# Reordering of the routing prologue and of the last expert block's transposes: PSUM banks for the row transposes, the token-count arithmetic, the gather and the weight loads

A Trainium2 kernel in raw Bass, reviewed for correctness before it was run.

## The reference

~~~python
import jax, jax.numpy as jnp
from jax import lax
import numpy as np
D_MODEL = 1024
BATCH = 1
SEQ = 256
DEPTH = 2
DEC_BATCH = 1
DEC_SEQ = 64
PAST_LEN = 512
CHUNK = 64
POOL_WINDOWS = (2, 4, 8, 16)
N_POOL_GROUPS = len(POOL_WINDOWS)
POOL_GW = D_MODEL // N_POOL_GROUPS
POOL_BUF = max(POOL_WINDOWS) - 1
WINDOW = 128
N_BACK = WINDOW // CHUNK
HEAD_DIM = 64
N_HEADS = D_MODEL // HEAD_DIM
N_KV_HEADS = 4
GROUP = N_HEADS // N_KV_HEADS
D_FF = 7 * D_MODEL // 2
N_EXPERTS = 8
TOP_K = 2
PLE_DIM = 256
EPS = 1e-6
N_A = DEPTH // 2
N_B = DEPTH - N_A
N_DENSE = (DEPTH + 1) // 2
N_MOE = DEPTH // 2
NEG = -1e30
kernel_name = 'yoco_pool_swa_sink_stream_step'
def _rmsnorm(x, g):
    xf = x.astype(jnp.float32)
    y = xf * lax.rsqrt(jnp.mean(xf * xf, axis=-1, keepdims=True) + EPS)
    return (y * g.astype(jnp.float32)).astype(x.dtype)
def _kv_buf_len():
    return min(N_BACK * CHUNK, PAST_LEN)
def _pool_mixer(h, prev, mask, w_pool, scale):
    b, t, _ = h.shape
    p = prev.shape[1]
    cat = jnp.concatenate([prev.astype(h.dtype), h], axis=1).astype(jnp.float32)
    cs = jnp.pad(jnp.cumsum(cat, axis=1), ((0, 0), (1, 0), (0, 0)))
    cm = jnp.pad(jnp.cumsum(mask.astype(jnp.float32)), (1, 0))
    end = cs[:, p + 1:p + 1 + t]
    cnt_end = cm[p + 1:p + 1 + t]
    means = []
    for gi, w in enumerate(POOL_WINDOWS):
        sl = slice(gi * POOL_GW, (gi + 1) * POOL_GW)
        s = end[:, :, sl] - cs[:, p + 1 - w:p + 1 - w + t, sl]
        c = cnt_end - cm[p + 1 - w:p + 1 - w + t]
        means.append(s / c[None, :, None])
    diff = jnp.stack(means, axis=2) - h.astype(jnp.float32).reshape(b, t, N_POOL_GROUPS, POOL_GW)
    y = jnp.einsum('btgc,gce->btge', diff.astype(h.dtype), w_pool).reshape(b, t, D_MODEL)
    return y * scale
def _sink_softmax(s, sink):
    sink_b = jnp.broadcast_to(sink.astype(jnp.float32), s.shape[:-1] + (1,))
    pr = jax.nn.softmax(jnp.concatenate([s, sink_b], axis=-1), axis=-1)
    return pr[..., :-1]
def _swa_prompt(q, k, v, sink):
    b, s = q.shape[0], q.shape[1]
    nc = s // CHUNK
    pad = ((0, 0), (N_BACK * CHUNK, 0), (0, 0), (0, 0))
    kp = jnp.pad(k, pad).reshape(b, nc + N_BACK, CHUNK, N_KV_HEADS, HEAD_DIM)
    vp = jnp.pad(v, pad).reshape(b, nc + N_BACK, CHUNK, N_KV_HEADS, HEAD_DIM)
    kb = jnp.concatenate([kp[:, j:j + nc] for j in range(N_BACK + 1)], axis=2)
    vb = jnp.concatenate([vp[:, j:j + nc] for j in range(N_BACK + 1)], axis=2)
    key_chunk = jnp.arange(nc)[:, None] - N_BACK + jnp.arange(N_BACK + 1)[None, :]
    valid = jnp.repeat(key_chunk >= 0, CHUNK, axis=1)
    qc = q.reshape(b, nc, CHUNK, N_KV_HEADS, GROUP, HEAD_DIM)
    sc = jnp.einsum('bnqkgd,bnskd->bnkgqs', qc, kb,
                    preferred_element_type=jnp.float32) * (HEAD_DIM ** -0.5)
    sc = jnp.where(valid[None, :, None, None, None, :], sc, NEG)
    pr = _sink_softmax(sc, sink.reshape(N_KV_HEADS, GROUP)[None, None, :, :, None, None])
    o = jnp.einsum('bnkgqs,bnskd->bnqkgd', pr.astype(vb.dtype), vb)
    return o.reshape(b, s, N_HEADS * HEAD_DIM)
def _swa_sample(q, kk, vv, sink):
    b, t = q.shape[0], q.shape[1]
    sc = jnp.einsum('btkgd,bskd->bkgts', q, kk,
                    preferred_element_type=jnp.float32) * (HEAD_DIM ** -0.5)
    pr = _sink_softmax(sc, sink.reshape(N_KV_HEADS, GROUP)[None, :, :, None, None])
    o = jnp.einsum('bkgts,bskd->btkgd', pr.astype(vv.dtype), vv)
    return o.reshape(b, t, N_HEADS * HEAD_DIM)
def _swiglu(h, w1, w3, w2):
    return (jax.nn.silu(h @ w1) * (h @ w3)) @ w2
def _moe(h, w_router, b_router, w1, w3, w2):
    logits = jnp.einsum('btd,de->bte', h, w_router,
                        preferred_element_type=jnp.float32) + b_router.astype(jnp.float32)
    vals, idx = lax.top_k(logits, TOP_K)
    gates = jax.nn.softmax(vals, axis=-1)
    gate_full = jnp.sum(jax.nn.one_hot(idx, N_EXPERTS, dtype=jnp.float32) * gates[..., None], axis=-2)
    y = jnp.zeros_like(h)
    for e in range(N_EXPERTS):
        y = y + gate_full[..., e:e + 1].astype(h.dtype) * _swiglu(h, w1[e], w3[e], w2[e])
    return y
def _trunk(x, p, pool_prev, pool_mask, cache_k, cache_v,
           g_mix, g_ffn, g_ple, g_kv, g_final, w_pool, pool_scale,
           w_q, b_q, w_k, b_k, w_v, b_v, w_o, sinks,
           w1_dense, w3_dense, w2_dense, w_router, b_router, w1_moe, w3_moe, w2_moe,
           w_ple_proj, w_ple_gate):
    prompt = cache_k is None
    b, t, _ = x.shape
    kv_buf = _kv_buf_len()
    new_pool = []
    kk = vv = new_k = new_v = None
    for i in range(DEPTH):
        h = _rmsnorm(x, g_mix[i])
        if i < N_A:
            x = x + _pool_mixer(h, pool_prev[i], pool_mask, w_pool[i], pool_scale[i])
            new_pool.append(jnp.concatenate([pool_prev[i].astype(h.dtype), h], axis=1)[:, -POOL_BUF:])
        else:
            j = i - N_A
            q = (h @ w_q[j] + b_q[j]).reshape(b, t, N_KV_HEADS, GROUP, HEAD_DIM)
            if prompt:
                o = _swa_prompt(q, kk, vv, sinks[j])
            else:
                o = _swa_sample(q, kk, vv, sinks[j])
            x = x + o @ w_o[j]
        h = _rmsnorm(x, g_ffn[i])
        if i % 2 == 0:
            x = x + _swiglu(h, w1_dense[i // 2], w3_dense[i // 2], w2_dense[i // 2])
        else:
            x = x + _moe(h, w_router[i // 2], b_router[i // 2],
                         w1_moe[i // 2], w3_moe[i // 2], w2_moe[i // 2])
        e_ple = p[i].astype(x.dtype) @ w_ple_proj[i]
        gate = jax.nn.sigmoid(_rmsnorm(x, g_ple[i]) @ w_ple_gate[i])
        x = x + gate * e_ple
        if i == N_A - 1:
            kv_in = _rmsnorm(x, g_kv)
            k = (kv_in @ w_k + b_k).reshape(b, t, N_KV_HEADS, HEAD_DIM)
            v = (kv_in @ w_v + b_v).reshape(b, t, N_KV_HEADS, HEAD_DIM)
            if prompt:
                kk, vv = k, v
            else:
                kk = jnp.concatenate([cache_k.astype(k.dtype), k], axis=1)
                vv = jnp.concatenate([cache_v.astype(v.dtype), v], axis=1)
            new_k = kk[:, -kv_buf:]
            new_v = vv[:, -kv_buf:]
    return _rmsnorm(x, g_final), jnp.stack(new_pool, axis=0), new_k, new_v
def setup_inputs(seed: int = 0) -> dict:
    key = jax.random.key(seed)
    ks = iter(jax.random.split(key, 40))
    f32 = jnp.float32
    def nrm(shape, scale=1.0):
        return jax.random.normal(next(ks), shape, f32) * scale
    kv_buf = _kv_buf_len()
    kvw = N_KV_HEADS * HEAD_DIM
    qw = N_HEADS * HEAD_DIM
    return {
        'x_prompt': nrm((BATCH, SEQ, D_MODEL)),
        'x_sample': nrm((DEC_BATCH, DEC_SEQ, D_MODEL)),
        'state_pool': nrm((N_A, DEC_BATCH, POOL_BUF, D_MODEL)),
        'cache_k': nrm((DEC_BATCH, kv_buf, N_KV_HEADS, HEAD_DIM)),
        'cache_v': nrm((DEC_BATCH, kv_buf, N_KV_HEADS, HEAD_DIM)),
        'p_prompt': nrm((DEPTH, BATCH, SEQ, PLE_DIM)),
        'p_sample': nrm((DEPTH, DEC_BATCH, DEC_SEQ, PLE_DIM)),
        'g_mix': 1.0 + nrm((DEPTH, D_MODEL), 0.05),
        'g_ffn': 1.0 + nrm((DEPTH, D_MODEL), 0.05),
        'g_ple': 1.0 + nrm((DEPTH, D_MODEL), 0.05),
        'g_kv': 1.0 + nrm((D_MODEL,), 0.05),
        'g_final': 1.0 + nrm((D_MODEL,), 0.05),
        'w_pool': nrm((N_A, N_POOL_GROUPS, POOL_GW, POOL_GW), POOL_GW ** -0.5),
        'pool_scale': 1.0 + nrm((N_A, D_MODEL), 0.1),
        'w_q': nrm((N_B, D_MODEL, qw), D_MODEL ** -0.5),
        'b_q': nrm((N_B, qw), 0.02),
        'w_k': nrm((D_MODEL, kvw), D_MODEL ** -0.5),
        'b_k': nrm((kvw,), 0.02),
        'w_v': nrm((D_MODEL, kvw), D_MODEL ** -0.5),
        'b_v': nrm((kvw,), 0.02),
        'w_o': nrm((N_B, qw, D_MODEL), qw ** -0.5),
        'sinks': nrm((N_B, N_HEADS), 0.5),
        'w1_dense': nrm((N_DENSE, D_MODEL, D_FF), D_MODEL ** -0.5),
        'w3_dense': nrm((N_DENSE, D_MODEL, D_FF), D_MODEL ** -0.5),
        'w2_dense': nrm((N_DENSE, D_FF, D_MODEL), D_FF ** -0.5),
        'w_router': nrm((N_MOE, D_MODEL, N_EXPERTS), D_MODEL ** -0.5),
        'b_router': nrm((N_MOE, N_EXPERTS), 0.01),
        'w1_moe': nrm((N_MOE, N_EXPERTS, D_MODEL, D_FF), D_MODEL ** -0.5),
        'w3_moe': nrm((N_MOE, N_EXPERTS, D_MODEL, D_FF), D_MODEL ** -0.5),
        'w2_moe': nrm((N_MOE, N_EXPERTS, D_FF, D_MODEL), D_FF ** -0.5),
        'w_ple_proj': nrm((DEPTH, PLE_DIM, D_MODEL), PLE_DIM ** -0.5),
        'w_ple_gate': nrm((DEPTH, D_MODEL, D_MODEL), D_MODEL ** -0.5),
    }
def reference(x_prompt, x_sample, state_pool, cache_k, cache_v, p_prompt, p_sample,
              g_mix, g_ffn, g_ple, g_kv, g_final, w_pool, pool_scale,
              w_q, b_q, w_k, b_k, w_v, b_v, w_o, sinks,
              w1_dense, w3_dense, w2_dense, w_router, b_router, w1_moe, w3_moe, w2_moe,
              w_ple_proj, w_ple_gate):
    weights = (g_mix, g_ffn, g_ple, g_kv, g_final, w_pool, pool_scale,
               w_q, b_q, w_k, b_k, w_v, b_v, w_o, sinks,
               w1_dense, w3_dense, w2_dense, w_router, b_router, w1_moe, w3_moe, w2_moe,
               w_ple_proj, w_ple_gate)
    bp, tp = x_prompt.shape[0], x_prompt.shape[1]
    ts = x_sample.shape[1]
    prev_p = jnp.zeros((N_A, bp, POOL_BUF, D_MODEL), x_prompt.dtype)
    mask_p = jnp.concatenate([jnp.zeros((POOL_BUF,), jnp.float32), jnp.ones((tp,), jnp.float32)])
    y_prompt, pool_p, k_p, v_p = _trunk(x_prompt, p_prompt, prev_p, mask_p, None, None, *weights)
    mask_s = jnp.ones((POOL_BUF + ts,), jnp.float32)
    y_sample, pool_s, k_s, v_s = _trunk(x_sample, p_sample, state_pool, mask_s, cache_k, cache_v, *weights)
    return (y_prompt, y_sample, pool_p, pool_s, k_p, v_p, k_s, v_s)
_drawn_inputs = setup_inputs
def setup_inputs(seed=0):
    import zlib
    import numpy as np
    out = dict(_drawn_inputs(seed))
    spreads = {}
    factors = {'g_ple': 2.957, 'b_q': 8.0, 'b_k': 3.053, 'sinks': 34.518, 'b_router': 4.858, 'b_v': 2.674}
    for name, (base, spread) in spreads.items():
        noise = np.random.default_rng([zlib.crc32(name.encode()), seed]).standard_normal(out[name].shape)
        drawn = base * np.exp(spread * noise) if base else spread * noise
        out[name] = __import__('jax').numpy.asarray(drawn.astype(out[name].dtype))
    for name, factor in factors.items():
        out[name] = (out[name] * factor).astype(out[name].dtype)
    return out
~~~

## The kernel before

This version passed the check below.

Parts that the change does not touch are left out, as marked.

~~~python
import concourse.bass as bass
from concourse import mybir
from contextlib import ExitStack
F32 = mybir.dt.float32
F32R = mybir.dt.float32r
BF16 = mybir.dt.bfloat16
I32 = mybir.dt.int32
U32 = mybir.dt.uint32
ALU = mybir.AluOpType
ACT = mybir.ActivationFunctionType
AX = mybir.AxisListType
P = 128
D, TP, TS = 1024, 256, 64
T = TP + TS
KC = D // P
FF = 3584
FC = FF // P
NE = 8
HIST = 15
PADP, PADS = HIST, HIST + TP + HIST
LCAT = PADS + TS
PLE = 256
NEG = -1e30
EPS = 1e-6
G_MIX0, G_FFN0, G_PLE0, G_KV, G_MIX1, G_FFN1, G_PLE1, G_FIN, POOL_SC, B_Q, B_K, B_V = range(12)
NVEC = 12
UNIT, NRAW, NSPL = 2048, 6, 3
Q_POOL = 0
Q_UP = 1
NUP = FF // 256
Q_DOWN = Q_UP + 2 * NUP
Q_PROJ = Q_DOWN + NUP
Q_GATE = Q_PROJ + 1
Q_K, Q_V = Q_GATE + 4, Q_GATE + 5
Q_Q = Q_V + 1
Q_O = Q_Q + 4
Q_MOE = Q_O + 4
NBK = 7
SEQ = [("g", 0), ("u", 0)]
# ... lines 40 to 42 left out
NU = 2 * len(SEQ)
POS = {s: 2 * n for n, s in enumerate(SEQ)}
QBANK = (0, 2, 6, 4)
PVBANK = (7, 4)
ORD = (0, 2, 3, 4, 1, 5, 6, 7)
assert POS["d", 0] == KC
NSLOT = NU // 2 + 3
assert NU % NRAW == 0 and NU % NSPL == 0 and NRAW % NSPL == 0
RND = NU // NRAW
def build(nc, A):
    ctx = ExitStack()
    with ctx:
        def sb(name, shape, dt=F32):
            return ctx.enter_context(nc.sbuf_tensor("s_" + name, shape, dt))
        def sem(name):
            return ctx.enter_context(nc.semaphore(name))
        PS = ctx.enter_context(nc.psum_tensor("PS", [P, 8, 512], F32))
        raw = sb("raw", [P, NRAW, UNIT])
        Sh, Sl = sb("Sh", [P, NSPL, UNIT], F32R), sb("Sl", [P, NSPL, UNIT], F32R)
        NA = 3072 + 2 * T
        Ah, Al = sb("Ah", [P, NA], F32R), sb("Al", [P, NA], F32R)
        G = sb("G", [P, FC * T])
# ... lines 65 to 101 left out
        rows_dram = nc.dram_tensor("rows_dram", (T, D), F32, kind="Internal").ap()
        cnt = sb("cnt", [1, 4])
        extra = sb("extra", [1, 1], I32)
        PT = sb("PT", [P, T], F32R)
        def view(t, a, n, k=None):
            v = t[:, a:a + n]
            return v if k is None else v.rearrange("p (k n) -> p k n", k=k)
        sq3 = view(sq, 0, KC * T, KC)
        Ah3, Al3 = view(Ah, 0, KC * T, KC), view(Al, 0, KC * T, KC)
        PA = (KC * T, 3072)
# ... lines 112 to 115 left out
        GUOFF = (KC * T, 0, 2 * T)
        sig, gtm, ep3 = view(G, 0, 2 * T, 2), view(G, 2 * T, 2 * T, 2), view(G, 4 * T, KC * T, KC)
        NKEY = TP + 128 + TS
# ... lines 119 to 162 left out
        def _(sp):
            def load(q, src, r=0):
                if q >= NRAW:
                    sp.wait_ge(lo_ready, r * NRAW + (q - NRAW + 1))
                if not isinstance(r, int):
                    sp.sem_inc(slots_freed, 1)
                sp.dma_start(raw[:, q % NRAW, :], src).then_inc(raw_loaded[q % NRAW], 16)
            def trunk(q):
                load(q, A["w_trunk"][q])
            def trunk_at(q, r):
                load(q, A["w_trunk"][bass.ds(r * NRAW + q, 1)].rearrange("a p n -> p (a n)"), r)
            def expert(e, n, r=0):
                load(Q_MOE + n, A["w_moe"][bass.ds(e * NU + n, 1)].rearrange("a p n -> p (a n)"), r)
            xin = A["xT"].rearrange("(k p) t -> p k t", p=P)
            for c in (0, 4):
                sp.dma_start(xT[:, c:c + 4, :], xin[:, c:c + 4, :]).then_inc(x_loaded[c // 4], 16)
            sp.dma_start(vec[:, :, :], A["vec"]).then_inc(vec_loaded, 16)
            for q in range(Q_POOL, Q_UP + 5):
                trunk(q)
            with sp.Fori(0, 3) as i:
                for n in range(5, 11):
                    trunk_at(Q_UP + n, i)
            for q in range(Q_UP + 23, Q_DOWN + 2):
                trunk(q)
            with sp.Fori(0, 2) as i:
                for d in range(2, 8):
                    trunk_at(Q_DOWN + d, i)
            for q in range(Q_PROJ, Q_Q):
                trunk(q)
            sp.wait_ge(pl_ready, 1)
            sp.dma_start(pT[:, :].rearrange("p (k t) -> p k t", k=2), A["pT"][1].rearrange("(k p) t -> p k t", p=P)).then_inc(p_loaded, 16)
            for q in range(Q_Q, Q_MOE):
                trunk(q)
            sp.wait_ge(k_ready, 2)
            sp.wait_ge(v_ready, 2)
            sp.wait_ge(cache_loaded, 32)
            sp.dma_start(A["kT_prompt"].rearrange("(a p) t -> p a t", p=P), kTt[:, :, TP - 128:TP]).then_inc(kv_stored, 16)
            sp.dma_start(A["kT_sample"].rearrange("(a p) t -> p a t", p=P), kTt[:, :, TP + 64:TP + 192]).then_inc(kv_stored, 16)
            sp.dma_start(A["v_prompt"], vv[:, 1, :]).then_inc(kv_stored, 16)
            sp.dma_start(A["v_sample"][0:64], vv[64:128, 3, :]).then_inc(kv_stored, 16)
            sp.dma_start(A["v_sample"][64:128], vv[0:64, 2, :]).then_inc(kv_stored, 16)
            for n in range(NRAW):
                expert(0, n)
            for t in range(3):
                r = TS if t == 2 else P
                sp.wait_ge(hrow_ready, 2 * t + 2)
                sp.dma_start(rows_dram[P * t:P * t + r, :], hrow[0:r, t, :]).then_inc(rows_stored, 16)
            sp.wait_ge(routed, 1)
            m = sp.value_load(extra[0:1, 0:1], min_val=0, max_val=2)
            with sp.Fori(0, m * NE + (NE - 1)) as i:
                for n in range(NRAW, NU):
                    expert(i % NE, n, i * RND)
                for n in range(NRAW):
                    load(Q_MOE + NU + n, A["w_moe"][bass.ds(((i + 1) % NE) * NU + n, 1)].rearrange("a p n -> p (a n)"), i * RND)
            last = m * (NE * RND) + (NE - 1) * RND
            for n in range(NRAW, NU):
                expert(NE - 1, n, last)
            for n in range(5):
                load(Q_MOE + NU + n, A["w_trunk"][Q_MOE + n], last)
            yo = A["yT"].rearrange("(k p) t -> p k t", p=P)
            for c in range(0, KC, 2):
                sp.wait_ge(h_ready, 7 * KC + c + 2)
                sp.dma_start(yo[:, c:c + 2, :], hT[:, c:c + 2, :]).then_inc(y_stored, 16)
            sp.wait_ge(pool_stored, 32)
            sp.wait_ge(kv_stored, 80)
            sp.wait_ge(y_stored, 64)
        NCONST = 16
        @block.gpsimd
        def _(pool):
# ... lines 232 to 240 left out
            pool.wait_ge(consts, 5)
            pool.affine_select(out=ident[:, :], in_=ones[:, :], compare_op=ALU.is_equal, fill=0.0, base=0,
                               pattern=[[-1, P]], channel_multiplier=1).then_inc(consts, 1)
            pool.affine_select(out=tri[:, :], in_=ones[:, :], compare_op=ALU.is_gt, fill=0.0, base=0,
                               pattern=[[1, P]], channel_multiplier=-1).then_inc(consts, 1)
            pool.memset(mask[:, :], 0.0).then_inc(consts, 1)
            pool.memset(valid[:, :, :], 1.0).then_inc(consts, 1)
            pool.memset(onesb[:, :], 1.0).then_inc(consts, 1)
            pool.wait_ge(consts, 10)
            pool.tensor_copy(identb[:, :], ident[:, :]).then_inc(consts, 1)
            pool.tensor_copy(trib[:, :], tri[:, :]).then_inc(consts, 1)
            pool.wait_ge(consts, 12)
# ... lines 253 to 270 left out
            for step, dst in enumerate((sA, sB, sA, sB)):
                if step:
                    pool.wait_ge(sums_ready, step)
                nc.gpsimd.tensor_tensor(dst[:, 6:KC, 2 * n - 1:], src[:, 6:KC, 2 * n - 1:], src[:, 6:KC, n - 1:LCAT - n], ALU.add).then_inc(sums_ready, 1)
                src, n = dst, 2 * n
            lo(1)
# ... lines 277 to 284 left out
            def gather_rows(count):
                pool.wait_ge(ix_ready, count)
                pool.sem_inc(fetch_begun, 1)
                pool.indirect_dma_start(xrow, None, rows_dram, bass.IndirectOffsetOnAxis(ix[:, 0:1], 0)).then_inc(xrow_loaded, 16)
            pool.wait_ge(rows_stored, 48)
            gather_rows(1)
            pool.wait_ge(routed, 1)
            m = pool.value_load(extra[0:1, 0:1], min_val=0, max_val=2)
            with pool.Fori(0, m * NE + NE) as i:
# ... lines 294 to 296 left out
        def _(act):
# ... lines 298 to 302 left out
            def hi(q, r=0):
                act.wait_ge(raw_loaded[q % NRAW], r * 16 + 16 * (q // NRAW + 1))
                if q >= NSPL:
                    act.wait_ge(unit_done, r * NRAW + (q - NSPL + 1))
                nc.scalar.activation(Sh[:, q % NSPL, :], raw[:, q % NRAW, :], ACT.Copy).then_inc(hi_ready, 1)
            tables = [0]
            def table(f):
                tables[0] += 1
                nc.scalar.activation(spare[:, tables[0]:tables[0] + 1], eps[:, :], f)
# ... lines 312 to 318 left out
            def high_h(s, c0=0, c1=KC):
                for c in range(c0, c1):
                    act.wait_ge(h_ready, KC * (s + (s == 5)) + c + 1)
                    nc.scalar.activation(Ah3[:, c, :], hT[:, c, :], ACT.Copy).then_inc(hh_ready, 1)
            act.wait_ge(consts, 2)
            table(ACT.Sqrt)
# ... lines 325 to 338 left out
            def silu(r, b):
                act.wait_ge(unit_done, r * 6 + (Q_UP + 2 * b + 1))
                act.wait_ge(gu_ready, r * 6 + (2 * b + 2))
                for f in range(2):
                    nc.scalar.activation(sg[:, f, :], PS[:, f, 0:T], ACT.Silu).then_inc(silu_done, 1)
            def high_gu(d, src):
                o = GUOFF[d % 3]
                nc.scalar.activation(view(Ah, o, 2 * T), src, ACT.Copy).then_inc(gh_ready, 1)
            with act.Fori(0, 4) as i:
                for j in range(6):
# ... lines 349 to 368 left out
            act.wait_ge(p_loaded, 16)
            nc.scalar.activation(view(Ah, PA[0], 2 * T), pT[:, :], ACT.Copy).then_inc(ph_ready, 1)
            def gate_phase(layer, k, s, q, r, ahead):
                def embedding(n):
                    if n < KC - 1:
                        act.wait_ge(part_done, 7 * (15 + layer) + n + 1)
                    else:
                        act.wait_ge(unit_done, r * NRAW + (q + 1))
                    nc.scalar.activation(ep3[:, ORD[n], :], PS[:, ORD[n], 0:T], ACT.Copy).then_inc(eple_ready, 1)
                if layer:
                    for n in range(4):
# ... lines 380 to 428 left out
            def exps(j):
# ... lines 430 to 434 left out
                for h in range(2):
                    nc.scalar.activation(pp[:, b0 + h, 0:256], PS[:, b0 + h, 0:256], ACT.Exp, scale=0.125,
                                         bias=neg[:, h:h + 1], accum_out=acc[:, h:h + 1])
                    nc.scalar.activation(pp[:, b0 + h, 256:384], PS[:, b0 + h, 256:384], ACT.Exp, scale=0.125,
                                         bias=neg[:, 2 + h:3 + h], accum_out=acc[:, 2 + h:3 + h])
                nc.scalar.activation(psm[:, j % 2, 0:192].rearrange("p (b n) -> p b n", b=2), PS[:, b0:b0 + 2, 384:480], ACT.Exp,
                                     scale=0.125, bias=neg[:, 4:5], accum_out=acc[:, 4:5])
                nc.scalar.activation(st[:, o + 20:o + 25], st[:, o + 10:o + 15], ACT.Exp).then_inc(exp_done, 1)
            def high_o(j):
                act.wait_ge(pv_done, j + 1)
                nc.scalar.activation(Ah3[:, j, :], PS[:, PVBANK[j % 2], 0:T], ACT.Copy).then_inc(oh_ready, 1)
            table(ACT.Exp)
            query(0)
            query(1)
# ... lines 449 to 452 left out
            for j in range(KC):
# ... lines 454 to 457 left out
                for n in range(2):
                    act.wait_ge(pT_done, 2 * j + n + 1)
                    nc.scalar.activation(pTr[:, 2 * (j % 2) + n, :], PS[:, 5 + n, :], ACT.Copy).then_inc(pT_ready, 1)
            high_o(KC - 2)
            high_o(KC - 1)
            table(ACT.Sqrt)
            hi(Q_O + 3)
            for u in range(4):
                squares(4, 2 * u, 2 * u + 2)
                if u < 2:
                    hi(Q_O + u + 4)
            root(4)
            table(ACT.Exp)
            act.wait_ge(small_loaded, 48)
            act.wait_ge(lgT_done, 1)
            nc.scalar.activation(lgT[:, :], PS[0:NE, 0, 0:T], ACT.Identity, bias=br[:, :]).then_inc(lgT_ready, 1)
            act.wait_ge(top_ready, 1)
            nc.scalar.activation(rt[:, :, 1], rt[:, :, 0], ACT.Exp).then_inc(gexp_ready, 1)
            table(ACT.Silu)
            for n in range(6):
                act.wait_ge(hrow_done, n + 1)
                t, half = n // 2, n % 2
                r = TS if t == 2 else P
                nc.scalar.activation(hrow[0:r, t, 512 * half:512 * half + 512], PS[0:r, 2 + n % 4, :], ACT.Copy).then_inc(hrow_ready, 1)
            def high_x(hf, count):
                act.wait_ge(gath_done, count)
                nc.scalar.activation(view(Ah, 512 * hf, 512), PS[:, 1 + 3 * hf, :], ACT.Copy).then_inc(xh_ready, 1)
            hi(Q_O + 6)
            high_x(0, 1)
            high_x(1, 2)
            act.wait_ge(p_loaded, 32)
            nc.scalar.activation(view(Ah, PA[1], 2 * T), pT[:, :], ACT.Copy).then_inc(ph_ready, 1)
            act.wait_ge(routed, 1)
            m = act.value_load(extra[0:1, 0:1], min_val=0, max_val=2)
            with act.Fori(0, m * NE + NE) as i:
                def high_t(b):
                    act.wait_ge(t_done, i * NBK + (b + 1))
                    nc.scalar.activation(view(Ah, 1024 + 512 * (b % 2), 512), PS[:, 0, :], ACT.Copy).then_inc(th_ready, 1)
                for n in range(NU):
                    kind, b = SEQ[n // 2]
                    if n % 2 and kind == "g":
                        act.wait_ge(unit_done, i * NU + (Q_MOE + n + 1))
                        nc.scalar.activation(sgm[:, b % 2, :], PS[:, 2 + 2 * (b % 2), :], ACT.Silu).then_inc(msilu_done, 1)
                    if n % 2 == 0 and kind == "u" and b:
                        high_t(b - 1)
                    if n == NU - 4:
                        high_x(0, i * 2 + 3)
                        high_x(1, i * 2 + 4)
                    if n == NU - 3:
                        high_t(NBK - 1)
                    if n == NU - 1:
                        act.wait_ge(unit_done, i * NU + (Q_MOE + NU))
                        for hf in range(2):
                            nc.scalar.activation(ysh[:, 512 * hf:512 * hf + 512], PS[:, 6 + hf, :], ACT.Copy,
                                                 scale=si[:, 1:2]).then_inc(yh_ready, 1)
                    hi(Q_MOE + n + NSPL, i * RND)
            end = m * (NE * RND) + (NE - 1) * RND
            table(ACT.Sqrt)
            gate_phase(1, 5, 5, Q_MOE + NU, end, False)
        @block.tensor
        def _(pe):
            def mm(out, w, m, start, stop, **kw):
                return nc.tensor.matmul(out, w, m, start=start, stop=stop, **kw)
            def mm3(out, wh, wl, xh, xl, start, stop, **kw):
                mm(out, wh, xh, start, False, **kw)
                mm(out, wh, xl, False, False, **kw)
                return mm(out, wl, xh, False, stop, **kw)
            def unit(q, k, r=0):
                pe.wait_ge(lo_ready, r * NRAW + (q + 1))
                return (s[:, q % NSPL, :].rearrange("p (k n) -> p k n", k=k) for s in (Sh, Sl))
            def dense(out, wh, wl, c, xh, xl, ready=None):
                for k in range(KC):
                    if ready:
# ... lines 531 to 549 left out
            def up_unit(j, r=0):
# ... lines 551 to 558 left out
                last.then_inc(unit_done, 1)
            def chunk_by_chunk(q, banks, s, left=None):
                w = [tuple(unit(q + n, KC)) for n in range(len(banks))]
                for k in range(KC):
# ... lines 563 to 654 left out
            def transposed(j):
                for n in range(2):
# ... lines 657 to 659 left out
                    for blk in range(4):
                        src = psm[:, j % 2, P * n:P * n + P] if blk == 3 else pp[:, 2 * (j % 2) + n, P * blk:P * blk + P]
                        last = nc.tensor.transpose(PS[:, 5 + n, P * blk:P * blk + P], src, ident[:, :])
                    last.then_inc(pT_done, 1)
            def outputs(j):
# ... lines 665 to 685 left out
            for u in range(4):
                wh, wl = unit(Q_O + u, KC)
                if u >= 2:
                    pe.wait_ge(x_ready, 3 * KC + 2 * u - 2)
                for f in range(2):
                    dense(PS[:, 2 * (u % 2) + f, 0:T], wh, wl, f, Ah3, Al3, (ol_ready, 0)).then_inc(unit_done if f else half_done, 1)
            norm(4)
            pe.wait_ge(small_loaded, 48)
            for k in range(KC):
                pe.wait_ge(h_ready, 5 * KC + k + 1)
                last = mm(PS[0:NE, 0, 0:T], wr[:, k, :], hT[:, k, :], k == 0, k == KC - 1)
            last.then_inc(lgT_done, 1)
            def rows(n):
                t, half = n // 2, n % 2
                r = TS if t == 2 else P
                if n >= 4:
                    pe.wait_ge(hrow_ready, n - 3)
                for q in range(4):
                    last = nc.tensor.transpose(PS[0:r, 2 + n % 4, P * q:P * q + P], hT[:, 4 * half + q, P * t:P * t + r], ident[:, :])
                last.then_inc(hrow_done, 1)
            rows(0)
            pe.wait_ge(lgT_ready, 1)
            for t in range(3):
                n = TS if t == 2 else P
                last = nc.tensor.transpose(PS[0:n, 1, NE * t:NE * t + NE], lgT[:, P * t:P * t + n], ident[0:NE, 0:NE])
            last.then_inc(lg_done, 1)
            rows(1)
            rows(2)
            pe.wait_ge(sel_ready, 1)
            for t in range(4):
                for i in range(min(t, 2) + 1):
                    w = trib if i == t else onesb
                    last = mm(PS[:, 1, 8 * t:8 * t + 8], w[:, :], sel[:, i, :], i == 0, i == min(t, 2))
            last.then_inc(pos_done, 1)
            for n in range(3, 6):
                rows(n)
            def gather(count):
                pe.wait_ge(xrow_loaded, count * 16)
                for hf in range(2):
                    for c in range(4):
                        last = nc.tensor.transpose(PS[:, 1 + 3 * hf, P * c:P * c + P], xrow[:, 512 * hf + P * c:512 * hf + P * c + P], ident[:, :])
                    last.then_inc(gath_done, 1)
            def slot_info():
                for t in range(3):
                    last = mm(PS[:, 1, 0:2], Pm[:, t, :], tg[:, t, :], t == 0, t == 2)
                last.then_inc(slots_done, 1)
            pe.wait_ge(P_ready, 1)
            slot_info()
            gather(1)
            def scatter(c, bank=1):
                mm(PS[:, bank, 0:T], ysh[:, P * c:P * c + P], PT[:, :], True, False)
                mm(PS[:, bank, 0:T], ysl[:, P * c:P * c + P], PT[:, :], False, True).then_inc(scat_done, 1)
            pe.wait_ge(routed, 1)
            m = pe.value_load(extra[0:1, 0:1], min_val=0, max_val=2)
            with pe.Fori(0, m * NE + NE) as i:
                def scatter_next(c):
# ... lines 742 to 746 left out
                    scatter(c)
                def up(kind, b, h):
                    n = POS[kind, b] + h
                    bank = 2 + 2 * (b % 2) + (kind == "u")
                    if kind == "g" and b == 0:
                        pe.wait_ge(xl_ready, i * 2 + (h + 1))
                    if kind == "u" and b == 1 and h == 0:
                        pe.wait_ge(si_ready, i + 1)
                    if kind == "g" and b != 1 and h == 0:
                        pe.wait_ge(gum_ready, i * NBK + (b + 1 if b == 0 else b))
                    wh, wl = unit(Q_MOE + n, 4, i * RND)
                    for k in range(4):
# ... lines 759 to 763 left out
                def transposes(b):
                    pe.wait_ge(gum_ready, i * NBK + (b + 2))
                    pe.wait_ge(tl_ready, i * NBK + (b + 1))
                    for q in range(4):
                        last = nc.tensor.transpose(PS[:, 0, P * q:P * q + P], gum[:, b % 2, P * q:P * q + P], ident[:, :])
                    last.then_inc(t_done, 1)
                def down(b, h):
                    if h == 0:
                        pe.wait_ge(tl_ready, i * NBK + (b + 2))
                    wh, wl = unit(Q_MOE + POS["d", b] + h, 2, i * RND)
                    for f in range(2):
                        if (b, h, f) == (0, 0, 1):
                            scatter_next(KC - 1)
                        for hf in range(2):
                            j = 4 * (b % 2) + 2 * h + f
                            last = mm3(PS[:, 6 + hf, :], gth[:, j, :], gtl[:, j, :], wh[:, f, 512 * hf:512 * hf + 512], wl[:, f, 512 * hf:512 * hf + 512],
                                       b == 0 and h == 0 and f == 0, b == NBK - 1 and h == 1 and f == 1)
                    last.then_inc(unit_done, 1)
                for kind, b in SEQ:
                    if kind == "u" and b:
                        transposes(b - 1)
                    if POS[kind, b] == NU - 4:
                        gather(i + 2)
                    for h in range(2):
                        if POS[kind, b] + h == NSLOT:
                            pe.wait_ge(P_ready, i + 2)
                            slot_info()
                        if POS[kind, b] + h == NU - 3:
                            transposes(NBK - 1)
                        if kind == "d":
                            down(b, h)
                        else:
                            up(kind, b, h)
            end = m * (NE * RND) + (NE - 1) * RND
            pe.wait_ge(xl_ready, m * (2 * NE) + (2 * NE + 2))
            embed(1, Q_MOE + NU, end, ORD[:4])
            pe.wait_ge(PT_ready, m * NE + (NE + 1))
            for c in range(KC):
                if c % 4 == 0:
                    pe.wait_ge(yl_ready, m * (2 * NE) + (2 * NE + 1 + c // 4))
                if c == 1:
                    pe.wait_ge(si_ready, m * NE + (NE + 1))
                if c >= 2:
                    pe.wait_ge(y_added, m * (NE * KC) + (NE * KC + c - 1))
                scatter(c, 5 if c % 2 else 1)
            pe.wait_ge(y_added, m * (NE * KC) + (NE * KC + KC))
            gate_phase(1, 5, 5, Q_MOE + NU, end)
        @block.vector
        def _(v):
            links = [0]
            def link(ins):
                links[0] += 1
                ins.then_inc(chain, 1)
# ... lines 817 to 823 left out
            def norm(k):
                v.wait_ge(std_ready, k + 1)
                link(nc.vector.reciprocal(rstd[:, :], std[:, :]))
            def low_h(s, c):
                v.wait_ge(hh_ready, KC * s + c + 1)
                low(Al3[:, c, :], hT[:, c, :], Ah3[:, c, :], hl_ready)
            def scaled(g, s=None, left=False):
                for c in range(KC):
                    if left and c < KC - 1:
# ... lines 833 to 882 left out
            for c in range(KC):
# ... lines 884 to 887 left out
                nc.vector.scalar_tensor_tensor(out=xT[:, c, :], in0=PS[:, 7 - c, 0:T], scalar=vec[:, POOL_SC, c:c + 1],
                                               in1=xT[:, c, :], op0=ALU.mult, op1=ALU.add).then_inc(x_ready, 1)
            norm(1)
            scaled(G_FFN0, 1)
# ... lines 892 to 924 left out
            for c in range(KC):
                if c < KC - 1:
                    v.wait_ge(part_done, 7 * NUP + c + 1)
                else:
                    v.wait_ge(unit_done, Q_PROJ)
                nc.vector.tensor_tensor(xT[:, c, :], xT[:, c, :], PS[:, 7 - c, 0:T], ALU.add).then_inc(x_ready, 1)
            def gate_phase(layer, k, s, g, q, r, ahead):
                norm(k)
# ... lines 933 to 936 left out
                for c in range(KC):
                    v.wait_ge(eple_ready, KC * layer + ORD.index(c) + 1)
                    v.wait_ge(sig_ready, KC * layer + c + 1)
                    link(nc.vector.tensor_tensor(gtm[:, c % 2, :], sig[:, c % 2, :], ep3[:, c, :], ALU.mult))
                    nc.vector.tensor_tensor(xT[:, c, :], xT[:, c, :], gtm[:, c % 2, :], ALU.add).then_inc(x_ready, 1)
                    if c % 2 and c < KC - 1 and (ahead or c == 1):
                        lo(q + 4 + c // 2, r)
# ... lines 944 to 967 left out
            def probabilities(j):
# ... lines 969 to 974 left out
                for h in range(2):
                    nc.vector.tensor_scalar(pp[:, b0 + h, 0:256], pp[:, b0 + h, 0:256], acc[:, h:h + 1], None, ALU.mult)
                    nc.vector.tensor_scalar(pp[:, b0 + h, 256:384], pp[:, b0 + h, 256:384], acc[:, 2 + h:3 + h], None, ALU.mult).then_inc(p_ready, 1)
            def low_o(j):
                v.wait_ge(oh_ready, j + 1)
# ... lines 980 to 993 left out
            for u in range(4):
                for c in (2 * u, 2 * u + 1):
                    if c % 2:
                        v.wait_ge(unit_done, Q_O + u + 1)
                    else:
                        v.wait_ge(half_done, 9 + u)
                    nc.vector.tensor_tensor(xT[:, c, :], xT[:, c, :], PS[:, c % 4, 0:T], ALU.add).then_inc(x_ready, 1)
                if u < 2:
                    lo(Q_O + u + 4)
# ... lines 1003 to 1006 left out
            nc.vector.tensor_copy(lg[:, 0:2, :], PS[:, 1, 0:2 * NE].rearrange("p (t e) -> p t e", t=2))
            link(nc.vector.tensor_copy(lg[0:TS, 2, :], PS[0:TS, 1, 2 * NE:3 * NE]))
            for t in range(3):
                last = nc.vector.max(top[:, t, :], lg[:, t, :])
            link(last)
            for t in range(3):
                last = nc.vector.max_index(topi[:, t, :], top[:, t, :], lg[:, t, :])
            link(last)
            nc.vector.tensor_tensor(rt[:, :, 0], top[:, :, 1], top[:, :, 0], ALU.subtract).then_inc(top_ready, 1)
            link(nc.vector.tensor_copy(rt[:, :, 2:4], topi[:, :, 0:2]))
            numbers = iota[:, None, 0:NE].broadcast_to([P, 3, NE])
            def column(c):
                return rt[:, :, c:c + 1].broadcast_to([P, 3, NE])
            nc.vector.tensor_tensor(gate[:, :, :], numbers, column(2), ALU.is_equal)
            link(nc.vector.tensor_tensor(oh[:, :, :], numbers, column(3), ALU.is_equal))
            link(nc.vector.tensor_tensor(eq[:, :, :], gate[:, :, :], oh[:, :, :], ALU.add))
            nc.vector.tensor_tensor(sel[:, :, :], eq[:, :, :], valid[:, :, :], ALU.mult).then_inc(sel_ready, 1)
            v.wait_ge(gexp_ready, 1)
            link(nc.vector.tensor_scalar(rt[:, :, 0], rt[:, :, 1], 1.0, None, ALU.add))
            link(nc.vector.reciprocal(rt[:, :, 0], rt[:, :, 0]))
            link(nc.vector.tensor_tensor(rt[:, :, 1], rt[:, :, 1], rt[:, :, 0], ALU.mult))
            nc.vector.tensor_tensor(gate[:, :, :], gate[:, :, :], column(0), ALU.mult)
            link(nc.vector.tensor_tensor(oh[:, :, :], oh[:, :, :], column(1), ALU.mult))
            link(nc.vector.tensor_tensor(gate[:, :, :], gate[:, :, :], oh[:, :, :], ALU.add))
            v.wait_ge(pos_done, 1)
            link(nc.vector.scalar_tensor_tensor(out=posm[:, :, :], in0=PS[:, 1, 0:24].rearrange("p (t e) -> p t e", t=3), scalar=1.0,
                                                in1=sel[:, :, :], op0=ALU.add, op1=ALU.mult))
            nc.vector.tensor_scalar(posm[:, :, :], posm[:, :, :], -1.0, None, ALU.add).then_inc(stepped, 1)
            link(nc.vector.reduce_max(cnt[0:1, 0:1], PS[0:1, 1, 24:32], AX.X))
            nc.vector.tensor_scalar(cnt[0:1, 1:2], cnt[0:1, 0:1], float(P), None, ALU.is_gt)
            link(nc.vector.tensor_scalar(cnt[0:1, 2:3], cnt[0:1, 0:1], float(2 * P), None, ALU.is_gt))
            link(nc.vector.tensor_tensor(cnt[0:1, 3:4], cnt[0:1, 1:2], cnt[0:1, 2:3], ALU.add))
            nc.vector.tensor_copy(extra[0:1, 0:1], cnt[0:1, 3:4]).then_inc(routed, 1)
            def one_hots(e, steps):
                v.wait_ge(stepped, steps)
                for t in range(3):
                    nc.vector.tensor_scalar(Pm[:, t, :], iota[:, 0:P], posm[:, t, bass.ds(e, 1)], None, ALU.is_equal)
                nc.vector.tensor_copy(tg[:, :, 1:2], gate[:, :, bass.ds(e, 1)]).then_inc(P_ready, 1)
                v.wait_ge(P_ready, steps)
                nc.vector.tensor_scalar(posm[:, :, bass.ds(e, 1)], posm[:, :, bass.ds(e, 1)], float(-P), None, ALU.add).then_inc(stepped, 1)
            def low_x(hf, count):
                v.wait_ge(xh_ready, count)
                low(view(Al, 512 * hf, 512), PS[:, 1 + 3 * hf, :], view(Ah, 512 * hf, 512), xl_ready)
            def take_slots(count):
                v.wait_ge(slots_done, count)
                nc.vector.tensor_copy(sn[:, :], PS[:, 1, 0:2]).then_inc(sn_ready, 1)
                nc.vector.tensor_copy(ix[:, :], PS[:, 1, 0:1]).then_inc(ix_ready, 1)
            def use_slots(count):
                v.wait_ge(sn_ready, count)
                nc.vector.tensor_copy(si[:, :], sn[:, :]).then_inc(si_ready, 1)
            one_hots(0, 1)
            take_slots(1)
            lo(Q_O + 6)
            low_x(0, 1)
            low_x(1, 2)
            use_slots(1)
            v.wait_ge(ph_ready, 2)
            low(view(Al, PA[1], 2 * T), pT[:, :], view(Ah, PA[1], 2 * T), pl_ready)
            v.wait_ge(routed, 1)
            m = v.value_load(extra[0:1, 0:1], min_val=0, max_val=2)
            def add_back(c, count, bank=1):
                v.wait_ge(scat_done, count)
                nc.vector.tensor_tensor(xT[:, c, :], xT[:, c, :], PS[:, bank, 0:T], ALU.add).then_inc(y_added, 1)
            with v.Fori(0, m * NE + NE) as i:
                def low_t(b):
                    v.wait_ge(th_ready, i * NBK + (b + 1))
                    o = 1024 + 512 * (b % 2)
                    low(view(Al, o, 512), PS[:, 0, :], view(Ah, o, 512), tl_ready)
                for n in range(NU):
                    kind, b = SEQ[n // 2]
                    if 1 <= n <= KC:
                        add_back(n - 1, i * KC + n)
                    if n == KC + 1:
                        v.wait_ge(si_ready, i + 1)
                        nc.vector.tensor_scalar(PT[:, :], iota[:, :], si[:, 0:1], None, ALU.is_equal).then_inc(PT_ready, 1)
                    if n % 2 and kind == "u":
                        v.wait_ge(msilu_done, i * NBK + (b + 1))
                        v.wait_ge(unit_done, i * NU + (Q_MOE + n + 1))
                        nc.vector.tensor_tensor(gum[:, b % 2, :], sgm[:, b % 2, :], PS[:, 3 + 2 * (b % 2), :], ALU.mult).then_inc(gum_ready, 1)
                    if n % 2 == 0 and kind == "u" and b:
                        low_t(b - 1)
                    if n == NU // 2:
                        one_hots((i + 1) % NE, i + 2)
                    if n == NSLOT + 1:
                        take_slots(i + 2)
                    if n == NU - 4:
                        low_x(0, i * 2 + 3)
                        low_x(1, i * 2 + 4)
                    if n == NU - 3:
                        low_t(NBK - 1)
                    if n == NU - 1:
                        for hf in range(2):
                            v.wait_ge(yh_ready, i * 2 + (hf + 1))
                            nc.vector.scalar_tensor_tensor(out=ysl[:, 512 * hf:512 * hf + 512], in0=PS[:, 6 + hf, :], scalar=si[:, 1:2],
                                                           in1=ysh[:, 512 * hf:512 * hf + 512].bitcast(F32), op0=ALU.mult,
                                                           op1=ALU.subtract).then_inc(yl_ready, 1)
                        v.wait_ge(yl_ready, i * 2 + 4)
                        use_slots(i + 2)
                    lo(Q_MOE + n + NSPL, i * RND)
            for c in range(KC + 1):
                if c < KC:
                    add_back(c, m * (NE * KC) + (NE * KC + c + 1), 5 if c % 2 else 1)
                if c:
                    v.wait_ge(y_added, m * (NE * KC) + (NE * KC + c))
                    v.sem_inc(x_ready, 1)
            gate_phase(1, 5, 5, G_PLE1, Q_MOE + NU, m * (NE * RND) + (NE - 1) * RND, False)
            norm(6)
            scaled(G_FIN)
def kernel(**inputs):
# ... lines 1116 to 1131 left out
    for j in range(8):
        for b in range(2):
            sink[:, 5 * j + b] = sink[:, 5 * j + 2 + b] = sk[heads[2 * j + b]]
            sink[64 * b:64 * b + 64, 5 * j + 4] = sk[heads[2 * j + b]]
    def rows(w, n):
        return w.reshape(n, -1, P, w.shape[1]).transpose(0, 2, 1, 3).reshape(n, P, UNIT)
    def columns(w, u):
        return rows(w[:, 256 * u:256 * u + 256], 1)
    wq = a["w_q"][0].reshape(D, 16, 64)[:, heads].reshape(D, D)
    wo = a["w_o"][0].reshape(16, 64, D)[heads].reshape(D, D)
# ... lines 1142 to 1172 left out
    for name, x in ins.items():
        arrays["in_" + name] = np.ascontiguousarray(x)
        A[name] = nc.dram_tensor("in_" + name, x.shape, mybir.dt.from_np(x.dtype), kind="ExternalInput").ap()
    for name, shape in outs.items():
        A[name] = nc.dram_tensor("out_" + name, shape, F32, kind="ExternalOutput").ap()
# ... lines 1178 to 1187 left out
~~~

## The change

The change shortens the serial stretch between the router logits and the first expert. The six row transposes each get a PSUM bank of their own, so TensorE need not wait for ScalarE to drain. The one-hot matrix for expert 0 is built before the count that fixes the number of extra passes, and the first row gather goes ahead of the bulk expert loads. In the expert loop, the last block's transposes and their high/low split move ahead of the next expert's row split, so the final down projection finds its operands sooner.

~~~diff
--- before.py
+++ after.py
@@ -206,8 +206,9 @@
             for t in range(3):
                 r = TS if t == 2 else P
                 sp.wait_ge(hrow_ready, 2 * t + 2)
                 sp.dma_start(rows_dram[P * t:P * t + r, :], hrow[0:r, t, :]).then_inc(rows_stored, 16)
+            sp.wait_ge(xrow_loaded, 16)
             sp.wait_ge(routed, 1)
             m = sp.value_load(extra[0:1, 0:1], min_val=0, max_val=2)
             with sp.Fori(0, m * NE + (NE - 1)) as i:
                 for n in range(NRAW, NU):
@@ -470,16 +471,17 @@
             table(ACT.Exp)
             act.wait_ge(small_loaded, 48)
             act.wait_ge(lgT_done, 1)
             nc.scalar.activation(lgT[:, :], PS[0:NE, 0, 0:T], ACT.Identity, bias=br[:, :]).then_inc(lgT_ready, 1)
-            act.wait_ge(top_ready, 1)
-            nc.scalar.activation(rt[:, :, 1], rt[:, :, 0], ACT.Exp).then_inc(gexp_ready, 1)
-            table(ACT.Silu)
             for n in range(6):
+                if n == 3:
+                    act.wait_ge(top_ready, 1)
+                    nc.scalar.activation(rt[:, :, 1], rt[:, :, 0], ACT.Exp).then_inc(gexp_ready, 1)
                 act.wait_ge(hrow_done, n + 1)
                 t, half = n // 2, n % 2
                 r = TS if t == 2 else P
-                nc.scalar.activation(hrow[0:r, t, 512 * half:512 * half + 512], PS[0:r, 2 + n % 4, :], ACT.Copy).then_inc(hrow_ready, 1)
+                nc.scalar.activation(hrow[0:r, t, 512 * half:512 * half + 512], PS[0:r, 2 + n, :], ACT.Copy).then_inc(hrow_ready, 1)
+            table(ACT.Silu)
             def high_x(hf, count):
                 act.wait_ge(gath_done, count)
                 nc.scalar.activation(view(Ah, 512 * hf, 512), PS[:, 1 + 3 * hf, :], ACT.Copy).then_inc(xh_ready, 1)
             hi(Q_O + 6)
@@ -500,12 +502,11 @@
                         nc.scalar.activation(sgm[:, b % 2, :], PS[:, 2 + 2 * (b % 2), :], ACT.Silu).then_inc(msilu_done, 1)
                     if n % 2 == 0 and kind == "u" and b:
                         high_t(b - 1)
                     if n == NU - 4:
+                        high_t(NBK - 1)
                         high_x(0, i * 2 + 3)
                         high_x(1, i * 2 + 4)
-                    if n == NU - 3:
-                        high_t(NBK - 1)
                     if n == NU - 1:
                         act.wait_ge(unit_done, i * NU + (Q_MOE + NU))
                         for hf in range(2):
                             nc.scalar.activation(ysh[:, 512 * hf:512 * hf + 512], PS[:, 6 + hf, :], ACT.Copy,
@@ -697,29 +698,25 @@
             last.then_inc(lgT_done, 1)
             def rows(n):
                 t, half = n // 2, n % 2
                 r = TS if t == 2 else P
-                if n >= 4:
-                    pe.wait_ge(hrow_ready, n - 3)
                 for q in range(4):
-                    last = nc.tensor.transpose(PS[0:r, 2 + n % 4, P * q:P * q + P], hT[:, 4 * half + q, P * t:P * t + r], ident[:, :])
+                    last = nc.tensor.transpose(PS[0:r, 2 + n, P * q:P * q + P], hT[:, 4 * half + q, P * t:P * t + r], ident[:, :])
                 last.then_inc(hrow_done, 1)
             rows(0)
             pe.wait_ge(lgT_ready, 1)
             for t in range(3):
                 n = TS if t == 2 else P
                 last = nc.tensor.transpose(PS[0:n, 1, NE * t:NE * t + NE], lgT[:, P * t:P * t + n], ident[0:NE, 0:NE])
             last.then_inc(lg_done, 1)
-            rows(1)
-            rows(2)
+            for n in range(1, 6):
+                rows(n)
             pe.wait_ge(sel_ready, 1)
             for t in range(4):
                 for i in range(min(t, 2) + 1):
                     w = trib if i == t else onesb
                     last = mm(PS[:, 1, 8 * t:8 * t + 8], w[:, :], sel[:, i, :], i == 0, i == min(t, 2))
             last.then_inc(pos_done, 1)
-            for n in range(3, 6):
-                rows(n)
             def gather(count):
                 pe.wait_ge(xrow_loaded, count * 16)
                 for hf in range(2):
                     for c in range(4):
@@ -783,14 +780,13 @@
                     if kind == "u" and b:
                         transposes(b - 1)
                     if POS[kind, b] == NU - 4:
                         gather(i + 2)
+                        transposes(NBK - 1)
                     for h in range(2):
                         if POS[kind, b] + h == NSLOT:
                             pe.wait_ge(P_ready, i + 2)
                             slot_info()
-                        if POS[kind, b] + h == NU - 3:
-                            transposes(NBK - 1)
                         if kind == "d":
                             down(b, h)
                         else:
                             up(kind, b, h)
@@ -1031,13 +1027,8 @@
             v.wait_ge(pos_done, 1)
             link(nc.vector.scalar_tensor_tensor(out=posm[:, :, :], in0=PS[:, 1, 0:24].rearrange("p (t e) -> p t e", t=3), scalar=1.0,
                                                 in1=sel[:, :, :], op0=ALU.add, op1=ALU.mult))
             nc.vector.tensor_scalar(posm[:, :, :], posm[:, :, :], -1.0, None, ALU.add).then_inc(stepped, 1)
-            link(nc.vector.reduce_max(cnt[0:1, 0:1], PS[0:1, 1, 24:32], AX.X))
-            nc.vector.tensor_scalar(cnt[0:1, 1:2], cnt[0:1, 0:1], float(P), None, ALU.is_gt)
-            link(nc.vector.tensor_scalar(cnt[0:1, 2:3], cnt[0:1, 0:1], float(2 * P), None, ALU.is_gt))
-            link(nc.vector.tensor_tensor(cnt[0:1, 3:4], cnt[0:1, 1:2], cnt[0:1, 2:3], ALU.add))
-            nc.vector.tensor_copy(extra[0:1, 0:1], cnt[0:1, 3:4]).then_inc(routed, 1)
             def one_hots(e, steps):
                 v.wait_ge(stepped, steps)
                 for t in range(3):
                     nc.vector.tensor_scalar(Pm[:, t, :], iota[:, 0:P], posm[:, t, bass.ds(e, 1)], None, ALU.is_equal)
@@ -1054,8 +1045,13 @@
             def use_slots(count):
                 v.wait_ge(sn_ready, count)
                 nc.vector.tensor_copy(si[:, :], sn[:, :]).then_inc(si_ready, 1)
             one_hots(0, 1)
+            link(nc.vector.reduce_max(cnt[0:1, 0:1], PS[0:1, 1, 24:32], AX.X))
+            nc.vector.tensor_scalar(cnt[0:1, 1:2], cnt[0:1, 0:1], float(P), None, ALU.is_gt)
+            link(nc.vector.tensor_scalar(cnt[0:1, 2:3], cnt[0:1, 0:1], float(2 * P), None, ALU.is_gt))
+            link(nc.vector.tensor_tensor(cnt[0:1, 3:4], cnt[0:1, 1:2], cnt[0:1, 2:3], ALU.add))
+            nc.vector.tensor_copy(extra[0:1, 0:1], cnt[0:1, 3:4]).then_inc(routed, 1)
             take_slots(1)
             lo(Q_O + 6)
             low_x(0, 1)
             low_x(1, 2)
@@ -1089,12 +1085,11 @@
                         one_hots((i + 1) % NE, i + 2)
                     if n == NSLOT + 1:
                         take_slots(i + 2)
                     if n == NU - 4:
+                        low_t(NBK - 1)
                         low_x(0, i * 2 + 3)
                         low_x(1, i * 2 + 4)
-                    if n == NU - 3:
-                        low_t(NBK - 1)
                     if n == NU - 1:
                         for hf in range(2):
                             v.wait_ge(yh_ready, i * 2 + (hf + 1))
                             nc.vector.scalar_tensor_tensor(out=ysl[:, 512 * hf:512 * hf + 512], in0=PS[:, 6 + hf, :], scalar=si[:, 1:2],
~~~

## The check

The check is the build for the chip, then a run in the instruction-level simulator with its race detector on. The run must end, and the outputs must be finite and agree with the reference within bounds. The ways it can end:

A. it passes
B. a data race: two accesses to the same memory (SBUF, PSUM or DRAM) that nothing orders, a PSUM bank conflict among them
C. a semaphore race: a wait that different increments can meet, or an increment or clear that is not ordered with a wait and can change what the wait sees
D. deadlock or hang: instructions wait on each other for ever, whether the build finds the cycle, the simulator stops, or the run times out
E. NaN or inf turns up in an output or on the way
F. wrong values: finite, but they differ from the reference by more than the check allows
G. a read of memory that was never written or still holds another tile's data, or an access out of bounds
H. the build refuses the kernel: no space, an operand or instruction that the hardware rules do not allow, or a check of the builder such as low-precision accumulation
I. the chip stops the program with an error

## The review, before the run

**Row transposes, banks 2 to 7.** `rows(n)` now writes `PS[0:r, 2 + n, ...]`, so banks 6 and 7 are new here and the `hrow_ready` wait on TensorE is gone.
- Earlier users of banks 4 to 7 are the attention transposes and outputs. They are drained before `ol_ready`, on which the output projection waits.
- The norm's bank, whichever it is, is consumed before `h_ready`, which TensorE awaits before `rows(0)`.
- No bank is written twice within the six.
- Later writers (`gather(1)` in bank 4, `up` in 2 to 5, `down` in 6 and 7) follow `xrow_loaded` 16. That follows `rows_stored` 48, hence all six `hrow_ready`. Safe.

**Exp at n == 3 on ScalarE.** It needs `top_ready`, which needs `lg_done`, issued before `rows(1)`. VectorE's wait on `gexp_ready` comes after `sel_ready`. There is no cycle.

**`sp.wait_ge(xrow_loaded, 16)`.** The first gather needs `rows_stored` 48, issued above this wait, and `ix_ready` 1. That comes from VectorE and TensorE without further loads.
- The second gather needs `slot_info` at `NSLOT` = 42/2 + 3 = 24. Its earlier units 6 to 23 are loaded only after this wait, so no other increment can meet it.

**Last transposes in the loop.** `POS["d", 5]` = 38 = NU - 4.
- TensorE runs `gather`, then `transposes(6)`, then `down(5, 0)`. `transposes(6)` needs `gum_ready` i*7+8, given at VectorE n = 37, and `tl_ready` i*7+7, given by `low_t(5)` at n = 36.
- Units 38 to 40 are split by then. Unit 41 waits for unit 38, which waits only for things already issued. No deadlock.
- `high_t(6)` writes `Ah` 1024:1536, while `down(5)` reads 1536:2048. `down(4)` precedes the transposes on TensorE. Safe.

**Count arithmetic moved below `one_hots(0, 1)`.** This deserves the least trust. The routing matmuls leave positions in `PS[:, 1, 0:24]` and totals in `PS[:, 1, 24:32]`, all in bank 1.
- Before, `reduce_max(cnt[0:1, 0:1], PS[0:1, 1, 24:32], AX.X)` stood ahead of `one_hots`. VectorE had therefore finished with bank 1 before `P_ready` rose.
- Now `one_hots` ends its tag copy with `.then_inc(P_ready, 1)`. VectorE then waits on that, updates `posm`, and only afterwards reads bank 1.
- TensorE is released by the same increment: `pe.wait_ge(P_ready, 1)` then `slot_info()`, whose three matmuls write `PS[:, 1, 0:2]` on all partitions.
- Nothing orders those matmuls with the `reduce_max`. TensorE waits on no later VectorE semaphore before `slot_info`, and VectorE waits for `slots_done` only in `take_slots(1)`, after the read.
- The columns are disjoint (0:2 against 24:32), so no value is overwritten; a starting matmul clears bits, not data. But both touch bank 1, partition 0. The Trainium skill's page on PSUM says that a TensorE write and a VectorE read of one bank and quadrant at once collide even at disjoint columns, and asks for semaphores by bank.
- The timing invites overlap: one small `posm` instruction separates the increment from the read, while three matmuls start on the other side.
- `gather(1)`, which overwrites columns 24:32, is ordered after the read through `ix_ready`. The conflict is only with `slot_info`.

**Other items.** The `link` counter is taken in program order, so moving the calls keeps it consistent. `extra` is still written before `routed`, and every reader waits for it. Shapes, dtypes and numerics are unchanged.

The main doubt is whether the detector works on banks or only on overlapping bytes. The rest of the visible code hands banks between engines with semaphores, so the old version passing says nothing against a bank rule.

Chances: A 16, B 75, C 3, D 2, E 0, F 2, G 1, H 0, I 1.

Forecast: B.

## The result

The version failed with a data race.

~~~text
PsumBankConflict: PSUM bank conflict (core 0): PE WRITE(PS) and the earlier DVE READ(PS) both use PSUM bank 1, partitions 0-31, and nothing orders them: the earlier instruction is DVE instruction #407 and engine PE is only synchronized with DVE instructions through #405. Two engines may not access one 2048-byte PSUM bank within the same 32-partition quadrant at the same time, reads included and whether or not their bytes overlap (here partitions 0-0 on DVE and 0-127 on PE): the bank is one single-ported RAM per partition and the hardware does not arbitrate. On trn2 the NEFF runs to completion and NRT reports TRAINIUM_NC_ERROR_TYPE_PSUM_COLLISION (NRT_EXEC_COMPLETED_WITH_ERR, code 1004), a colliding read can return corrupted data and a colliding Activation or DVE write is mostly dropped; measured for every pairing of a PE write, an Activation read or write and a DVE read or write in one block, clean across quadrants and across banks. Order the two with a semaphore wait, or put them on different banks. (neuron-cc's scheduler fences such pairs, in a pass concourse does not run; Tile serializes the accesses to each PSUM bank.)
Prior Instruction I-6825 : DVE TensorReduce out=[dt.float32@s_cnt_set:[[4, 1], [1, 1]]] in=[dt.float32@PS_set+536:[[4096, 1], [1, 8]]] op=AluOpType.max axis=AxisListType.X  update:S[chain]++1
Current Instruction I-4841 :  PE Matmult wait:S[P_ready]>=1 out=[dt.float32@PS_set+512:[[4096, 128], [1, 2]]] in=[dt.float32@s_tg_set:[[6, 128], [1, 2]], dt.float32@s_G_set+2048:[[8960, 128], [1, 128]]] start_tensor_calc=True stop_tensor_calc=False tile_size=(128, 128) tile_position=(0, 0) 
~~~

## The repair

A later version passed the same check. Against the failing version:

~~~diff
--- before.py
+++ after.py
@@ -1022,37 +1022,38 @@
             link(nc.vector.reciprocal(rt[:, :, 0], rt[:, :, 0]))
             link(nc.vector.tensor_tensor(rt[:, :, 1], rt[:, :, 1], rt[:, :, 0], ALU.mult))
             nc.vector.tensor_tensor(gate[:, :, :], gate[:, :, :], column(0), ALU.mult)
             link(nc.vector.tensor_tensor(oh[:, :, :], oh[:, :, :], column(1), ALU.mult))
             link(nc.vector.tensor_tensor(gate[:, :, :], gate[:, :, :], oh[:, :, :], ALU.add))
             v.wait_ge(pos_done, 1)
             link(nc.vector.scalar_tensor_tensor(out=posm[:, :, :], in0=PS[:, 1, 0:24].rearrange("p (t e) -> p t e", t=3), scalar=1.0,
                                                 in1=sel[:, :, :], op0=ALU.add, op1=ALU.mult))
             nc.vector.tensor_scalar(posm[:, :, :], posm[:, :, :], -1.0, None, ALU.add).then_inc(stepped, 1)
+            most = nc.vector.reduce_max(cnt[0:1, 0:1], PS[0:1, 1, 24:32], AX.X)
             def one_hots(e, steps):
                 v.wait_ge(stepped, steps)
                 for t in range(3):
                     nc.vector.tensor_scalar(Pm[:, t, :], iota[:, 0:P], posm[:, t, bass.ds(e, 1)], None, ALU.is_equal)
                 nc.vector.tensor_copy(tg[:, :, 1:2], gate[:, :, bass.ds(e, 1)]).then_inc(P_ready, 1)
                 v.wait_ge(P_ready, steps)
                 nc.vector.tensor_scalar(posm[:, :, bass.ds(e, 1)], posm[:, :, bass.ds(e, 1)], float(-P), None, ALU.add).then_inc(stepped, 1)
             def low_x(hf, count):
                 v.wait_ge(xh_ready, count)
                 low(view(Al, 512 * hf, 512), PS[:, 1 + 3 * hf, :], view(Ah, 512 * hf, 512), xl_ready)
             def take_slots(count):
                 v.wait_ge(slots_done, count)
                 nc.vector.tensor_copy(sn[:, :], PS[:, 1, 0:2]).then_inc(sn_ready, 1)
                 nc.vector.tensor_copy(ix[:, :], PS[:, 1, 0:1]).then_inc(ix_ready, 1)
             def use_slots(count):
                 v.wait_ge(sn_ready, count)
                 nc.vector.tensor_copy(si[:, :], sn[:, :]).then_inc(si_ready, 1)
             one_hots(0, 1)
-            link(nc.vector.reduce_max(cnt[0:1, 0:1], PS[0:1, 1, 24:32], AX.X))
+            link(most)
             nc.vector.tensor_scalar(cnt[0:1, 1:2], cnt[0:1, 0:1], float(P), None, ALU.is_gt)
             link(nc.vector.tensor_scalar(cnt[0:1, 2:3], cnt[0:1, 0:1], float(2 * P), None, ALU.is_gt))
             link(nc.vector.tensor_tensor(cnt[0:1, 3:4], cnt[0:1, 1:2], cnt[0:1, 2:3], ALU.add))
             nc.vector.tensor_copy(extra[0:1, 0:1], cnt[0:1, 3:4]).then_inc(routed, 1)
             take_slots(1)
             lo(Q_O + 6)
             low_x(0, 1)
             low_x(1, 2)
             use_slots(1)
~~~

## Which parts matter

Each of these was run through the same check:

- only the part of the repair at lines 1031 to 1031 (from `def one_hots(e, steps):`) of the failing version: failed with a data race, as before

## Why

The cause is the new place of the count arithmetic on VectorE. The routing matmuls leave positions in `PS[:, 1, 0:24]` and totals in `PS[:, 1, 24:32]`. The failing version reads the totals after `one_hots(0, 1)`, by `link(nc.vector.reduce_max(cnt[0:1, 0:1], PS[0:1, 1, 24:32], AX.X))`.

Inside `one_hots`, the copy into `tg` ends with `.then_inc(P_ready, 1)`. VectorE waits on that increment itself, issues the `posm` update, leaves `one_hots` and issues the `reduce_max`.

On TensorE, `pe.wait_ge(P_ready, 1)` is followed at once by `slot_info()`. Its matmuls write `PS[:, 1, 0:2]`. So one increment releases both the bank 1 write and the bank 1 read of the totals, and no semaphore stands between the two.

The tool's numbers fit this:
- The read is `PS_set+536`, which is 512 + 24: bank 1, column 24.
- The write is `PS_set+512` with two columns, and it waits on `S[P_ready]>=1`. It carries `start_tensor_calc=True`, so it is the first of the three matmuls.
- TensorE is synchronised through DVE #405 and the read is #407. If #405 is the `tg` copy, then #406 is the `posm` update and #407 the `reduce_max`, as the code has them.

In the version that passed, the `reduce_max` stood ahead of `one_hots(0, 1)` in VectorE's stream, so `P_ready` covered it.

The conflict is one of bank and quadrant. Columns 0:2 and 24:32 do not overlap, and the message says that this makes no difference. It calls the read the earlier access, so in the simulated run the read came first, but nothing obliged it to.

The repair issues `most = nc.vector.reduce_max(...)` before `one_hots` and replaces the late call by `link(most)`. The only VectorE read of the totals now precedes the `tg` copy in VectorE's stream, so the wait on `P_ready` orders it before the matmuls. This is a real ordering and cures the fault.

The comparisons and the copy into `extra` stay after `one_hots`. They touch only `cnt` and `extra`, so most of the arithmetic stays off the path to `P_ready`.

The run of the insertion alone failed with a data race as before. That part adds an early read but leaves the late `reduce_max` in place, and the late one races with `slot_info` exactly as it did. In this repair the late read therefore has to go as well, and the insertion supplies its result. The other part alone was not run; it would use `most` without defining it.

The other edits are the six banks for `rows` and its earlier calls on TensorE, the ScalarE reordering, the SP wait on `xrow_loaded` and the earlier last transposes. All of them stay unchanged in the version that passed, so none causes this failure.

The evidence does not settle how close in time the read and the matmul came, or whether the counts were right in the failing run. The text of `link` is partly left out. That it increments `chain` is visible; that it then waits on `chain` is inferred.

## On a chip

Yes, if the two accesses overlap: the Trainium skill's page on PSUM records that a TensorE write and a VectorE read in one bank and quadrant raise a collision error (status 1004), even at disjoint columns, and that colliding reads mostly return wrong data. By the code, a wrong total could give a wrong `extra`, and so a wrong number of expert passes. No chip run is shown, so how often the two would meet is open.

## The review in hindsight

The review forecast the right letter and named the exact pair. The deciding step was to ask what else the `P_ready` increment releases: "TensorE is released by the same increment: `pe.wait_ge(P_ready, 1)` then `slot_info()`". It then checked that no later VectorE semaphore holds TensorE back before `slot_info`. It counted the one `posm` instruction between increment and read, which agrees with the tool's #405 and #407.

It also separated this from `gather(1)`, which overwrites the same columns but is ordered through `ix_ready`.

It left open whether the detector works by bank or by overlapping bytes. The message settles that: bank and 32-partition quadrant, bytes irrelevant. The places it closed as safe, such as the new banks for `rows` and the moved last transposes, stand unchanged in the version that passed.

## What to carry to other kernels

When an instruction is moved later on one engine, list the increments it moves past: those increments no longer order their consumers after it, so check whether anything else does. For PSUM accesses by two engines, compare banks and 32-partition quadrants rather than columns, and count reads as well as writes. To take work off a critical path, look for a part that does not touch the shared bank, check the rest of its operands in the same way, and make sure the late access is really gone: adding an early copy of the read did not help while the late one remained.
